# A change to a kernel

A Trainium2 kernel in Tile. Each change is traced through the code before it is run; then its result is given, and at the end why.

## The inputs

From the reference program:

~~~python
D_MODEL = 1024
BATCH = 1
SEQ = 1024
DEPTH = 1
HEAD_DIM = 64
FOX_HEADS = 8
NSA_HEADS = 8
NSA_KV_GROUPS = 2
NSA_REP = NSA_HEADS // NSA_KV_GROUPS
CMP_BLOCK = 32
CMP_STRIDE = 16
CMP_HIDDEN = 256
SLC_BLOCK = 64
SLC_TOPK = 16
WINDOW = 512
Q_BLOCK = 128
REL_BUCKETS = 32
REL_MAX_DIST = 128
D_FF = 4 * D_MODEL
RMS_EPS = 1e-6
NEG_INF = -1e30
FORCED_SCORE = 1e4
SCALE = HEAD_DIM ** -0.5
FOX_W = FOX_HEADS * HEAD_DIM
NSA_W = NSA_HEADS * HEAD_DIM
KV_W = NSA_KV_GROUPS * HEAD_DIM
IN_SPLITS = (FOX_W, FOX_W, FOX_W, FOX_HEADS,
             NSA_W, KV_W, KV_W, KV_W, KV_W, KV_W, KV_W, 3 * NSA_HEADS,
             D_MODEL, D_MODEL)
IN_WIDTH = sum(IN_SPLITS)
kernel_name = "hybrid_fox_nsa_gated_block"
_drawn_inputs = setup_inputs
def setup_inputs(seed: int = 0) -> dict:
    key = jax.random.key(seed)
    ks = jax.random.split(key, 20)
    def w(k, shape, fan_in):
        return jax.random.normal(k, shape, jnp.float32) * fan_in ** -0.5
    def gain(k, shape):
        return 1.0 + 0.05 * jax.random.normal(k, shape, jnp.float32)
    nrm = lambda k, shape: jax.random.normal(k, shape, jnp.float32)
    L = DEPTH
    return {
        "x": nrm(ks[0], (BATCH, SEQ, D_MODEL)),
        "rel_bias_table": 0.5 * nrm(ks[1], (REL_BUCKETS, NSA_HEADS)),
        "g_attn": gain(ks[2], (L, D_MODEL)),
        "w_in": w(ks[3], (L, D_MODEL, IN_WIDTH), D_MODEL),
        "b_forget": 3.0 + 0.5 * nrm(ks[4], (L, FOX_HEADS)),
        "cmp_pe_k": 0.5 * nrm(ks[5], (L, CMP_BLOCK, HEAD_DIM)),
        "cmp_w1_k": w(ks[6], (L, CMP_BLOCK * HEAD_DIM, CMP_HIDDEN), CMP_BLOCK * HEAD_DIM),
        "cmp_w2_k": w(ks[7], (L, CMP_HIDDEN, HEAD_DIM), CMP_HIDDEN),
        "cmp_pe_v": 0.5 * nrm(ks[8], (L, CMP_BLOCK, HEAD_DIM)),
        "cmp_w1_v": w(ks[9], (L, CMP_BLOCK * HEAD_DIM, CMP_HIDDEN), CMP_BLOCK * HEAD_DIM),
        "cmp_w2_v": w(ks[10], (L, CMP_HIDDEN, HEAD_DIM), CMP_HIDDEN),
        "w_br_fox": w(ks[11], (L, FOX_W, D_MODEL), FOX_W),
        "w_br_nsa": w(ks[12], (L, NSA_W, D_MODEL), NSA_W),
        "w_out": w(ks[13], (L, D_MODEL, D_MODEL), D_MODEL),
        "g_mlp": gain(ks[14], (L, D_MODEL)),
        "w_ff1": w(ks[15], (L, D_MODEL, D_FF), D_MODEL),
        "w_ff2": w(ks[16], (L, D_FF, D_MODEL), D_FF),
        "g_final": gain(ks[17], (D_MODEL,)),
    }
def setup_inputs(seed=0):
    import zlib
    import numpy as np
    out = dict(_drawn_inputs(seed))
    spreads = {}
    factors = {'g_attn': 3.498, 'cmp_pe_k': 7.772}
    for name, (base, spread) in spreads.items():
        noise = np.random.default_rng([zlib.crc32(name.encode()), seed]).standard_normal(out[name].shape)
        drawn = base * np.exp(spread * noise) if base else spread * noise
        out[name] = __import__('jax').numpy.asarray(drawn.astype(out[name].dtype))
    for name, factor in factors.items():
        out[name] = (out[name] * factor).astype(out[name].dtype)
    return out
~~~

## The kernel

This version passes the check below. Parts that the changes do not touch are left out, as marked.

~~~python
import math
from contextlib import ExitStack, nullcontext
import numpy as np
import concourse.bass as bass
import concourse.tile as tile
from concourse import mybir
from concourse.masks import make_identity
F32 = mybir.dt.float32
FR = mybir.dt.float32r
BF = mybir.dt.bfloat16
AF = mybir.ActivationFunctionType
OP = mybir.AluOpType
PSUM = bass.MemoryType.PSUM
DRAM = bass.MemoryType.DRAM
P = 128
T = 1024
D = 1024
NT = 8
H = 512
HD = 64
NH = 8
# ... lines 22 to 24 left out
CPAD = 64
# ... lines 26 to 28 left out
HUGE = 3.0e38
O_FQ, O_FK, O_FV, O_FL = 0, 512, 1024, 1536
O_NQ, O_KC, O_VC, O_KS, O_VS, O_KW, O_VW = 1544, 2056, 2184, 2312, 2440, 2568, 2696
O_NG, O_GA, O_GB = 2824, 2848, 3872
# ... lines 33 to 49 left out
class Steps:
    def __init__(self):
        self.steps, self.late, self.ws = [], [], []
    def add(self, cost, fn, w=None):
        if w is not None:
            self.ws.append((len(self.steps), w))
        self.steps.append((cost, fn))
        if cost:
            for e in self.late:
                e[0] -= cost
            while self.late and self.late[0][0] <= 0:
                _, c, f, w = self.late.pop(0)
                self.add(c, f, w)
    def after(self, wait, cost, fn, w=None):
        if self.late:
            wait = max(wait, self.late[-1][0])
        self.late.append([wait, cost, fn, w])
    def wait(self):
        return self.late[-1][0] if self.late else 0
    def flush(self):
        while self.late:
            _, c, f, w = self.late.pop(0)
            self.add(c, f, w)
def interleave(a, b, lead=1.0):
# ... lines 74 to 76 left out
    while i < len(a) or j < len(b):
        if j >= len(b) or (i < len(a) and ca / ta <= cb / tb * lead):
            ca += a[i][0]
            out.append(a[i])
            i += 1
        else:
            cb += b[j][0]
            out.append(b[j])
            j += 1
    return out
def run(steps):
    for _, f in steps:
# ... lines 89 to 94 stand in the diff
        self.w_in = a["w_in"]
        self.wq, self.seq, self.wpos, self.wloaded, self.wdone = [], [], {}, [], []
    def pools(self):
        tc, ctx = self.tc, self.ctx
        self.cp = ctx.enter_context(tc.tile_pool(name="const", bufs=1))
        self.small = ctx.enter_context(tc.tile_pool(name="small", bufs=2))
        self.dp = ctx.enter_context(tc.tile_pool(name="dram", bufs=1, space=DRAM))
        self.ps = ctx.enter_context(tc.tile_pool(name="ps", bufs=1, space=PSUM))
        self.wp = ctx.enter_context(tc.tile_pool(name="wp", bufs=2))
        self.big = ctx.enter_context(tc.tile_pool(name="big", bufs=4))
        self.accs = self.ps.tile([P, H], F32, tag="A", bufs=1, name="accs")
        self.an = 0
    def psS(self, name):
        return self.ps.tile([P, H], F32, tag="S", bufs=3, name=name)
    def psT(self, name):
# ... lines 110 to 113 left out
    def psP(self, name):
        return self.ps.tile([P, H], F32, tag="Pj", bufs=2, name=name)
    def mm(self, *a, **k):
        self.last = self.nc.tensor.matmul(*a, **k)
    def tr(self, *a, **k):
        self.last = self.nc.tensor.transpose(*a, **k)
    def wadd(self, parts, name, shape=(8, P), pool=None, gates=False, now=False):
        self.wq.append((parts, name, shape, pool, gates))
        if now:
            self.place(len(self.wq) - 1)
        return len(self.wq) - 1
    def place(self, w):
        if w not in self.wpos:
            self.wpos[w] = len(self.seq)
            self.seq.append(w)
    def commit(self, st):
        st.flush()
        for _, w in sorted(st.ws):
# ... lines 132 to 138 stand in the diff
            for sl, src in parts:
                self.nc.sync.dma_start(raw if sl is None else raw[:, :, sl], src)
            self.wloaded.append(raw)
    def wsplit(self, n):
        nc = self.nc
        while len(self.wdone) <= min(n, len(self.seq) - 1, self.wcap):
            m = len(self.wdone)
            _, name, shape, pool, gates = self.wq[self.seq[m]]
            raw = self.wloaded[m]
            if gates:
                st = self.wgate
                nc.scalar.copy(st[:, :, 0:32], raw)
                nc.vector.tensor_sub(st[:, :, 32:64], raw, st[:, :, 0:32].bitcast(F32))
                self.wdone.append((st, None))
                continue
            p, t, b = (pool() if callable(pool) else pool) or (self.wp, "w", self.SPL)
            th, tl = (t, t) if callable(pool) else (t + "h", t + "l")
            hi = p.tile([P, *shape], FR, tag=th, bufs=b, name=f"wh_{name}")
            lo = p.tile([P, *shape], FR, tag=tl, bufs=b, name=f"wl_{name}")
            nc.scalar.copy(hi, raw)
            nc.vector.tensor_sub(lo, raw, hi.bitcast(F32))
            self.wdone.append((hi, lo))
    RAW, SPL = 2, 3
    split = []
# ... lines 163 to 168 stand in the diff
        n = self.wpos[w]
        self.wload(n + 1)
        self.wsplit(n)
        self.wload(n + self.RAW)
        if ahead:
            if self.wq[w][1] in self.LATE and len(self.wdone) == n + 1:
                with self.tc.issue_after(self.split[1][0]), self.tc.issue_after(self.split[1][1]):
                    self.wsplit(n + 1)
            self.wsplit(n + 1)
            self.wload(n + 1 + self.RAW)
        return self.wdone[n]
    def wcols(self, c0, n=P):
        return self.w_in[:, c0:c0 + n].rearrange("(k p) c -> p k c", p=P)
# ... lines 182 to 187 left out
    def consts(self):
        nc, cp, a, tmp = self.nc, self.cp, self.a, self.att
        m = self.cmask = cp.tile([P, P], F32, name="cmask")
        nc.gpsimd.memset(m, 0.0)
        nc.gpsimd.affine_select(out=m, in_=m, compare_op=OP.is_ge, fill=BIG, base=0,
# ... lines 193 to 195 left out
        nc.gpsimd.affine_select(out=self.rv, in_=self.rv, compare_op=OP.is_ge, fill=0.0, base=-31,
                                pattern=[[0, 1]], channel_multiplier=1)
        rows = tmp.tile([32, P], F32, tag="ot", bufs=3, name="rows")
        nc.sync.dma_start(rows[0:16], a["cmp_pe_k"].rearrange("l (t s) d -> (l t) (s d)", s=2))
        nc.sync.dma_start(rows[16:32], a["cmp_pe_v"].rearrange("l (t s) d -> (l t) (s d)", s=2))
        pt = self.psA("rowsT")
        self.tr(pt[:, 0:32], rows, self.idn[:32, :32])
# ... lines 203 to 206 left out
    def rstd(self, xt, junk, name):
# ... lines 208 to 211 left out
        nc.scalar.activation(s, ss, AF.Sqrt, scale=1.0 / D, bias=self.eps)
        v = sp.tile([P, 1], F32, tag="v", name="v_" + name)
        nc.vector.tensor_scalar(v, ss, 1.0 / D, EPS, op0=OP.mult, op1=OP.add)
        return self.newton(s, v, name)
    def newton(self, s, v, name):
# ... lines 217 to 220 left out
        nc.vector.scalar_tensor_tensor(t, y, v, y, OP.mult, OP.mult)
        nc.vector.tensor_scalar(t, t, -0.5, 1.5, op0=OP.mult, op1=OP.add)
# ... lines 223 to 225 left out
    def big_tile(self, name, dtype=FR):
        return self.big.tile([P, 8, H], dtype, tag="big", name=name)
    def norm(self, x, y, g, junk, name):
        r = self.rstd(x, junk, name)
        for c in range(2):
            cs = slice(c * H, c * H + H)
            self.normed = self.nc.vector.scalar_tensor_tensor(y[c], x[:, cs], r, g[c], OP.mult, OP.mult).ins
    def turn_tile(self, y, half, j, name, psf=None):
        nc = self.nc
        hi, lo = self.hT[half]
# ... lines 236 to 244 left out
    def proj(self, st, n, half, name, done, psf=None, parts=1):
# ... lines 246 to 248 left out
        def part(q, i):
            hi, lo = self.wget(n, name not in self.LATE or half > 0 or i >= 4)
# ... lines 251 to 253 left out
            hh, hl = self.hT[half]
            ops = ((hi, hh), (hi, hl), (lo, hh)) if parts > 1 else ((lo, hh), (hi, hl), (hi, hh))
            mm = [(w, h, k) for w, h in ops for k in range(8)]
# ... lines 257 to 265 left out
    def proj_half(self, st, n, half, name, done, psf=None):
# ... lines 267 to 270 left out
    def phase_a(self, qs):
        nc, tc, x, fp = self.nc, self.tc, self.a["x"], self.att
        self.hT = [(self.big_tile(f"hTh{h}"), self.big_tile(f"hTl{h}")) for h in range(2)]
# ... lines 274 to 278 left out
        wz = fp.tile([P, H], BF, tag="vt", bufs=self.VT, name="wz")
        nc.vector.memset(wz, 0.0)
        xts = []
        def load(i):
            if i % 2 == 0:
                self.xt = fp.tile([P, 2, T], F32, tag="K", bufs=4, name=f"x_{i // 2}")
            nc.sync.dma_start(self.xt[:, i % 2], x[i * P:(i + 1) * P, :])
            xts.append(self.xt[:, i % 2])
        wps = self.psP("wps")
        for _ in range(self.WARM):
# ... lines 289 to 295 left out
        self.wgate = self.wp.tile([P, 8, P], FR, tag="wh", bufs=self.SPL, name="wh_g")
# ... lines 297 to 306 left out
        def split(steps, at):
            tot, c, k, out = sum(c for c, _ in steps), 0.0, 0, [[]]
            for e in steps:
                if k < len(at) and c >= at[k] * tot:
                    k += 1
                    out.append([])
                out[-1].append(e)
                c += e[0]
            return out
# ... lines 316 to 429 left out
        for half in range(2):
# ... lines 431 to 440 left out
        tb, oh, far = tmp[0:32, 0:NH], tmp[0:32, 8:138], tmp[0:32, 256:384]
# ... lines 442 to 450 left out
        u = fp.tile([8, 2048], F32, tag="V", bufs=2, name="u")
# ... lines 452 to 471 left out
    def q_pair(self, st, c0, name, out, bufs, psf=None):
        nc = self.nc
        n = self.wadd([(None, self.wcols(c0))], name)
        def done(half, ps):
            if half == 0:
                out["q"] = [self.att.tile([P, T], FR, tag="Q", bufs=bufs, name=f"Q{name}_{j}") for j in range(2)]
            c = slice(half * H, half * H + H)
            for j, q in enumerate(out["q"]):
                own = slice(64 * j, 64 * j + 64)
                oth = slice(64 - 64 * j, 128 - 64 * j)
                nc.scalar.activation(q[own, c], ps[own], AF.Copy, scale=-SCALE)
                nc.vector.scalar_tensor_tensor(q[oth, c], ps[own], -SCALE, q[own, c].bitcast(F32),
                                               OP.mult, OP.subtract)
        for half in range(2):
            self.proj_half(st, n, half, name, lambda ps, half=half: done(half, ps), psf)
    def k_pair(self, st, parts, name, alloc, late=None):
# ... lines 488 to 490 left out
        def done(half, ps):
            if half == 0:
                box["k"] = alloc()
            c = slice(half * H, half * H + H)
            for j, (kk, ll) in enumerate(box["k"]):
                own = slice(64 * j, 64 * j + 64)
                oth = slice(64 - 64 * j, 128 - 64 * j)
                nc.scalar.copy(kk[own, c], ps[own])
                nc.scalar.copy(kk[oth, c], ps[own])
                nc.vector.tensor_sub(ll[own, c], ps[own], kk[own, c].bitcast(F32))
                nc.gpsimd.tensor_scalar(ll[oth, c], ll[own, c].bitcast(F32), 1.0, 1.0, op0=OP.mult, op1=OP.mult)
        for half in range(2):
# ... lines 503 to 509 left out
    def v_pair(self, st, parts, name, out, bufs, psf=None, pool=None):
# ... lines 511 to 513 left out
        def done(half, ps):
            if half == 0:
                out["v"] = self.att.tile([P, NT, 2, P], FR, tag="V", bufs=bufs, name=f"V{name}")
            vt = self.att.tile([P, H], F32, tag="vt", bufs=self.VT, name=f"vt{name}{half}")
            nc.scalar.copy(vt, ps)
            box[half] = vt
# ... lines 520 to 528 left out
        for half in range(2):
# ... lines 530 to 534 left out
    def compress(self, st, c0, w1, w2, pecol, name, last):
# ... lines 536 to 540 left out
        def done(half, ps):
            if half == 0:
                box["eb"] = self.att.tile([P, 2, T], F32, tag="K", bufs=4, name=f"e_{name}")
                box["e"] = box["eb"][:, 0].rearrange("p (g m) -> p g m", g=2)
            pv = ps.rearrange("p (m s) -> p m s", s=2)
            for g in range(2):
                for s in range(2):
                    nc.scalar.copy(box["e"][64 * s:64 * s + 64, g, half * 256:half * 256 + 256],
                                   pv[64 * g:64 * g + 64, :, s])
# ... lines 550 to 592 left out
        for half in range(2):
            self.proj_half(st, n, half, name, lambda ps, half=half: done(half, ps))
        s1 = st[-1]
        s1.after(0, 0, lambda: blocks(0))
        for r in range(4):
            s1.after(s1.wait() + self.CW[0], 12 * 110, lambda r=r: mats(r), ns[r])
        s1.after(s1.wait() + self.CW[1], 2 * TR, turn)
        s1.after(s1.wait() + self.CW[1], 8 * 60, lambda: last(*box["hw"]))
# ... lines 601 to 635 left out
        def done(half, ps):
            s = self.att.tile([P, H], F32, tag="vt", bufs=self.VT, name=f"sg{c0}_{f}{half}")
            nc.scalar.activation(s, ps, AF.Tanh, scale=0.5)
            nc.gpsimd.tensor_scalar(s, s, 0.5, 0.5, op0=OP.mult, op1=OP.add)
            nc.sync.dma_start(dst[f * P:(f + 1) * P, half * H:(half + 1) * H], s)
        for half in range(2):
# ... lines 642 to 680 left out
        for x, (p, nm, _) in enumerate(rows):
# ... lines 682 to 684 left out
        for x, (p, _, gate) in enumerate(rows):
            self.scaled = nc.gpsimd.tensor_scalar(p, p, r[:, x:x + 1], 1.0 if gate is None else gate,
                                                  op0=OP.mult, op1=OP.mult).ins
    def turn(self, blocks, dst, name, fold=False):
# ... lines 689 to 702 left out
        src = pt[:, 0:n]
        if len(th.shape) == 3:
            src = src.rearrange("p (a b) -> p a b", b=th.shape[2])
        two = nc.scalar.copy(th, src).ins, nc.vector.tensor_sub(tl, src, th.bitcast(F32)).ins
        self.split = self.split + [two] * (len(self.split) < 2)
# ... lines 708 to 716 left out
        rows = slice(64 * js[0], 64 * js[-1] + 64)
# ... lines 718 to 720 left out
        on, c = self.on[q0 // H], slice(q0 % H, q0 % H + 256)
# ... lines 722 to 729 left out
        return self.att.tile([P, T], F32, tag="P1", bufs=2, name=name)
    def pv(self, chunks, acc_name, done, whole=False):
# ... lines 732 to 755 left out
        steps = []
# ... lines 757 to 772 left out
        rows, s1 = {}, []
# ... lines 774 to 802 left out
        blk = lambda x, t: rows[x][:, t * P:(t + 1) * P]
# ... lines 804 to 816 left out
        dst = self.of_d[h * HD:(h + 1) * HD, :]
        s2 = self.pv(chunks, f"f{h}_{g}", lambda acc: self.finish(acc, (j,), dst, g * 256, f"f{h}_{g}"))
        return s1, s2
    def nsa_unit(self, p, g, qf, ksf, kwf, vf):
        nc = self.nc
        g_ = p // 2
        rows, s1 = {}, []
# ... lines 824 to 838 left out
        def row(kind, j, x, w, tag, nm):
            if (kind, j, x) not in rows:
                rows[kind, j, x] = self.att.tile([P, w], F32, tag=tag, bufs=2, name=nm)
            return rows[kind, j, x]
        s1.append((0, load_bias))
        for j in range(2):
            h = 2 * p + j
            for x, i in enumerate((a, b)):
# ... lines 847 to 857 left out
                near = 0 if n <= H else min(e - CPAD for _, e in self.pieces(CPAD + n) if e - CPAD >= n - H)
                spans = [(0, CPAD, "c", lambda i=i, j=j: rows["wc"][:, j, 56 - 8 * i:56 - 8 * i + CPAD], dc)]
                if near:
                    spans.append((CPAD, CPAD + near, "s",
                                  lambda near=near, h=h: self.farb[:, h:h + 1].to_broadcast([P, near]), dp))
# ... lines 863 to 881 left out
        of = lambda x: (lambda acc: acc.rearrange("p (j x q) -> p j x q", j=2, x=2)[:, :, x])
        two = lambda t: t.rearrange("p (j q) -> p j q", j=2)
# ... lines 884 to 901 left out
        dst = None if (p, g) in self.KEEP else self.on_d[p * P:(p + 1) * P, :]
        s2 = self.pv(chunks, f"n{p}_{g}", lambda acc: self.finish(acc, (0, 1), dst, g * 256, f"n{p}_{g}"), True)
        return s1, s2
    KEEP = (3, 1), (3, 2)
    gorder = (3, 0, 2, 1)
    norder = (0, 3, 1, 2)
    def order(self, p):
        return self.norder
    LAT = 2000.0
    def attend(self, units, feed, holds=(), calls={}):
        cum = [0.0]
        for c, _ in feed:
# ... lines 914 to 923 left out
        def rate():
            done, lo, hi = cum[self.fed], 0.0, 1e9
            for t, kind, c in bounds:
                slope = (c - done) / max(t - self.att_ns, 500.0)
                if kind == 0 and c > done:
                    if slope > hi:
                        return hi
                    lo = max(lo, slope)
                elif kind == 1 and c >= done and t > self.att_ns:
                    if slope < lo:
                        return lo
                    hi = min(hi, slope)
# ... lines 936 to 953 left out
        def emit(steps):
            for e in steps:
# ... lines 956 to 961 left out
                if c:
                    trail.append((self.att_ns, self.last.ins))
                    self.ends = self.ends[-11:] + [self.last.ins]
                self.owed += c * rate()
                while free() and self.owed >= 0.5 * (cum[self.fed + 1] - cum[self.fed]):
                    one()
        prev, mark = [], 0.0
        for self.unit, (s1, s2, k) in enumerate(units + [([], [], len(feed))]):
            while self.fed < k:
# ... lines 971 to 973 left out
            while prev and free() and self.att_ns + cum[self.fed] - mark < (self.LAT if self.unit > 1 else self.LAT1):
                one()
            both = interleave(s1, prev, self.LEAD)
            at = max([i for i, x in enumerate(both) if any(x is y for y in s1)], default=-1) + 1
# ... lines 978 to 988 left out
    def attention(self):
# ... lines 990 to 994 left out
        def fox_qkv(st, p):
            out = {}
            def alloc():
                kt = [self.att.tile([P, 2, T], FR, tag="K", bufs=4, name=f"Kf{p}_{j}") for j in range(2)]
                out["k"] = [(x[:, 0], x[:, 1]) for x in kt]
                return out["k"]
            psf = self.psS if len(st) == 4 else None
            self.k_pair(st, [(None, self.wcols(O_FK + p * P))], f"fk{p}", alloc)
            self.q_pair(st, O_FQ + p * P, f"fq{p}", out, 4, psf)
            self.v_pair(st, [(None, self.wcols(O_FV + p * P))], f"fv{p}", out, 2, psf,
                        (lambda: (self.att, "PT", self.PTB)) if psf else None)
            return out
        qs4, f1 = [Steps() for _ in range(4)], Steps()
        self.early = {n: lambda: (self.att, "Q", 4) for n in ("fq0", "fv0")}
        self.gates(qs4)
        pairs = [fox_qkv(qs4, 0)]
        for st in qs4:
            self.commit(st)
        gl = [(O_GA, f, self.ga_d) for f in range(8)] + [(O_GB, f, self.gb_d) for f in range(8)]
        dl, holds = [0], []
        for p in range(1, 4):
            holds.append((len(f1.steps), 8 * (p - 1)))
            pairs.append(fox_qkv((f1,), p))
            f1.flush()
            dl.append(len(f1.steps))
# ... lines 1020 to 1026 stand in the diff
            out = kvs[g]
            def alloc():
                kst = self.att.tile([P, 2, CPAD + T], FR, tag="KS", bufs=1, name=f"ks{g}")
                kwt = self.att.tile([P, 2, T], FR, tag="KW", bufs=1, name=f"kw{g}")
                for x in range(2):
                    nc.gpsimd.tensor_scalar(kst[:, x, 0:CPAD], self.kcmp[:, g, x, :].bitcast(F32), 1.0, 1.0,
                                            op0=OP.mult, op1=OP.mult)
                out["ks"] = (kst[:, 0], kst[:, 1])
                out["kw"] = (kwt[:, 0], kwt[:, 1])
                return [(kst[:, 0, CPAD:], kst[:, 1, CPAD:]), out["kw"]]
            self.k_pair((st,), two(g, O_KS, O_KW), f"nk{g}", alloc, late)
        def nsa_v(st, g):
            self.v_pair((st,), two(g, O_VS, O_VW), f"nv{g}", kvs[g], 2)
        def nsa_q(st, p):
            out = {}
# ... lines 1042 to 1050 stand in the diff
        while len(gl) > self.NGATE:
            self.branch_gate((f2,), *gl.pop(0))
        nsa_v(f2, 1)
        nsa_q(f2, 2)
        f2.flush()
        late = []
        holds2.append((len(f2.steps), 7))
        nsa_k(f2, 1, late)
        f2.flush()
        for g in self.norder:
            due.append(late[g > 1])
        holds2.append((late[0] - 1, 8))
        nsa_q(f2, 3)
        f2.flush()
        due += [len(f2.steps)] * 4
        while len(gl) > self.HALVES:
            self.branch_gate((f2,), *gl.pop(0))
        fa, fb = Steps(), Steps()
        while gl:
            self.branch_gate((fa, fb), *gl.pop(0))
        f2.flush()
        base = len(f2.steps)
        f2.ws += [(base + i, w) for i, w in fa.ws]
        f2.steps += fa.steps
        f2.add(0, self.load_of)
        base = len(f2.steps)
        f2.ws += [(base + i, w) for i, w in fb.ws]
        f2.steps += fb.steps
        holds2.append((len(f2.steps), 9))
        f2.add(0, lambda: self.load_on(()))
        due[14] = len(f2.steps)
        base = len(f2.steps)
        self.branch_fox(f2)
        for n, at in enumerate(self.ON):
            at += base
            f2.ws = [(i + (i >= at), w) for i, w in f2.ws]
            f2.steps.insert(at, (0, lambda n=n: self.load_on((n,))))
        holds2.append((at, 13))
        self.commit(f2)
        self.commit(f2)
        with tc.tile_pool(name="fox", bufs=2) as fp:
            self.att = fp
            self.phase_a([st.steps for st in qs4])
            with tc.issue_after(self.turned[1]), tc.issue_after(self.last.ins):
                u = self.rel_tables()
            for q, st in enumerate(qs4[2:]):
                if q:
                    with tc.issue_after(self.logs):
                        self.rel_table_y(u)
# ... lines 1100 to 1106 stand in the diff
                for g in self.gorder:
                    units.append((*self.fox_unit(h, g, lambda o=o, j=j: o["q"][j], lambda o=o, j=j: o["k"][j],
                                                 lambda o=o: o["v"]), dl[h // 2]))
# ... lines 1110 to 1118 stand in the diff
                for g in self.order(p):
                    units.append((*self.nsa_unit(p, g, lambda j, o=o: o["q"][j], lambda kv=kv: kv["ks"],
                                                 lambda kv=kv: kv["kw"], lambda kv=kv: kv["v"]), due[len(units)]))
            self.WS, self.WV = 1.0, 1.0
            tail, k = 0.0, len(f2.steps)
            while tail < self.LEAVE:
                k -= 1
# ... lines 1126 to 1133 stand in the diff
    ON3 = 16
    FILL = {(2, 0): -9, (2, 1): -7, (3, 0): -5, (3, 1): -4}
    FST = 6
    def load_o(self, tiles, src, js, name):
        nc = self.nc
        for j in js:
            for half, t in enumerate(tiles):
                c = slice(0, H)
                if name == "on" and j == 3:
                    c = (slice(0, 256), slice(256, H))[half]
                raw = self.att.tile([P, H], F32, tag="vt", bufs=self.VT, name=f"or{name}{half}{j}")
                nc.sync.dma_start(raw[:, c], src[j * P:(j + 1) * P, half * H + c.start:half * H + c.stop])
                nc.scalar.copy(t[:, j, c], raw[:, c])
                nc.gpsimd.tensor_sub(t[:, 4 + j, c], raw[:, c], t[:, j, c].bitcast(F32))
# ... lines 1148 to 1151 left out
    def branch(self, st, wa, stage, name, of, done, wide=False):
        nc = self.nc
        ns = [self.wadd([(None, wa[:, f2 * 256:f2 * 256 + 256].rearrange("(k p) c -> p k c", p=P))],
                        f"br{name}{f2}", shape=(4, 256)) for f2 in range(4)]
        order = [(f, half) for f in range(8) for half in range(2)]
        if wide:
            order = [(f, half) for fs in (range(6), range(6, 8)) for half in (0, 1) for f in fs]
        for x, (f, half) in enumerate(order):
            n, fx, box = ns[f // 2], f % 2, {}
            def part(i, f=f, fx=fx, half=half, n=n, box=box, x=x):
                at = self.FILL.get((x, i), -1)
                with (self.tc.issue_after(self.ends[at]) if wide and x > 1 else nullcontext()):
                    part_(i, f, fx, half, n, box, x)
            def part_(i, f, fx, half, n, box, x):
                hi, lo = self.wget(n)
                if i == 0:
                    box["sg"] = stage(f, half)
                    psf = self.psS if wide and x % 5 > 1 else self.psP
                    box["ps"] = psf(f"br{name}{f}{half}")
                o = of()[half]
                mm = [(w, k + d) for ks in ((0, 1, 2), (3,)) for w, d in ((lo, 0), (hi, 4), (hi, 0))
                      for k in ks]
                for m in range(6 * i, 6 * i + 6):
                    w, k = mm[m]
                    self.mm(box["ps"], w[:, k % 4, fx * P:(fx + 1) * P], o[:, k],
                                     start=m == 0, stop=m == 11)
                if i == 1:
                    done(f, half, box["ps"], box["sg"])
            for i in range(2):
                st.add(6 * MM, lambda i=i, part=part: part(i), n)
    def branch_fox(self, st):
        nc = self.nc
        def done(f, half, ps, sg):
            nc.vector.tensor_mul(sg, ps, sg)
            nc.sync.dma_start(self.ga_d[f * P:(f + 1) * P, half * H:(half + 1) * H], sg)
# ... lines 1187 to 1189 left out
                sg = self.att.tile([P, H], F32, tag="vt", bufs=self.VT, name=f"msf{f}{half}")
# ... lines 1191 to 1198 left out
        self.of = [self.big_tile(f"of{half}") for half in range(2)]
        self.load_o(self.of, self.of_d, range(4), "of")
    def merge(self):
# ... lines 1202 to 1206 left out
        xp = self.o4 = self.ctx.enter_context(tc.tile_pool(name="o4", bufs=8))
# ... lines 1208 to 1210 left out
        def done(f, half, ps, sg):
            sg, pf = sg
            nc.vector.tensor_mul(sg, ps, sg)
            nc.vector.tensor_add(sg, sg, pf)
            if mrg[half] is None:
                mrg[half] = (hx_tile(f"mh{half}") if half else self.big_tile("mh0"), hx_tile(f"ml{half}"))
            th, tl = (t[:, f] for t in mrg[half])
            nc.scalar.copy(th, sg)
            nc.vector.tensor_sub(tl, sg, th.bitcast(F32))
# ... lines 1220 to 1244 left out
        def wpart(acc, xx, w, k0, t, first, last):
            hi, lo = self.wget(w)
# ... lines 1247 to 1251 left out
        def x1_done(i, ch, acc):
# ... lines 1253 to 1256 left out
            if ch == 1:
                nc.sync.dma_start(self.x1_d[i * P:(i + 1) * P, :], x)
                junk = dest("t1" if th else "b11", j, self.big_tile, whole=True)
                r = self.rstd(x.rearrange("p (a b) -> p a b", b=P), junk, f"m{i}")
                for c in range(2):
                    cs = slice(c * H, c * H + H)
                    nc.vector.scalar_tensor_tensor(x[:, cs], x[:, cs], r, gm[:, cs], OP.mult, OP.mult)
                ys[i] = [x[:, 0:H], x[:, H:D]]
        def wout(r):
# ... lines 1266 to 1268 left out
            def part(n, i):
                u, ch = blocks[n]
                mine = [x for x in range(8) if blocks[x][1] == ch]
                first, last = n == mine[0], n == mine[-1]
# ... lines 1273 to 1287 left out
        V = self.hv = {}
# ... lines 1289 to 1293 left out
        def dest(key, j, alloc, whole=False):
# ... lines 1295 to 1298 left out
        def split(key, j, src, alloc):
            hi, lo = dest(key, j, alloc)
            nc.scalar.copy(hi, src)
            self.tlast = nc.vector.tensor_sub(lo, src, hi.bitcast(F32)).ins
        def first_half(j, c):
            pv = turned(ys[j], c, f"m{j}")
            hi, lo = dest("b21" if c else "b11", j, self.big_tile)
# ... lines 1306 to 1312 left out
        def second_half(j, c):
            pv = turned(ys[4 + j], c, f"m{4 + j}")
            t1 = q(odd[:, j % 2])
            if c == 0:
                nc.vector.tensor_sub(t1, pv, bf[j][:, 0:4, :])
                split("t1", j, t1, self.big_tile)
                return
            two = xp.tile([P, 2, H], F32, tag="o", name=f"bt_{j}")
            b22, t2 = q(two[:, 0]), q(two[:, 1])
            nc.scalar.copy(b22, pv)
            nc.vector.tensor_sub(t2, b22, t1)
            split("t2", j, t2, self.big_tile)
            nc.vector.tensor_sub(t1, t2, bf[j][:, 0:4, :])
            split("t3", j, t1, hx_tile)
            nc.vector.tensor_sub(t2, bf[j][:, 4:8, :], t2)
            rest.append(lambda: (split("b22", j, b22, hx_tile), split("t4", j, t2, hx_tile)))
        rest = []
        def placed(at, extra, steps):
            for n, (c, f) in sorted([*zip(at, extra), *enumerate(steps)], key=lambda x: x[0]):
                if c:
                    with tc.issue_after(self.last.ins), tc.high_priority(offset=0 if n == int(n) else self.TP):
# ... lines 1334 to 1338 left out
        run(wout(0))
        self.wload(self.wpos[wo[1, *self.WO[1][-1]]])
# ... lines 1341 to 1353 left out
        done, self.defer = self.defer, None
        for u in range(self.LEADU):
            done[u, 0]()
        for u in range(self.LEADU):
            done[u, 1]()
            rest[u]()
    WOT = (0, 1, 4, 5), (2, 3), (6, 7)
    WO = ([(u, ch) for ch in range(2) for u in range(4)],
          [(3, 1), (2, 1), (3, 0), (2, 0), (1, 1), (1, 0), (0, 0), (0, 1)],
          [(0, 1), (0, 0), (1, 0), (1, 1), (2, 0), (2, 1), (3, 0), (3, 1)])
    AT1 = (6.1, 7.1, 8.1, 9.1, 10.1, 11.1)
    AT2 = (1.1, 3.1, 8.1, 9.1, 11.1, 12.1, 11.2, 13.2)
    AT3 = (12.1, 13.1, 14.1, 15.1, 13.2)
# ... lines 1367 to 1372 stand in the diff
    GROUP_OF = (0, 0, 1, 1, 2, 2, 3)
    def ff1_prepare(self):
        self.hid_d = self.dp.tile([self.NU, 7, P, H], F32, name="hid_d")
        self.raw1, self.wop, self.uns = {}, {}, {}
    def raw_half(self, u, x):
        if (u, x) not in self.raw1:
            if (u, x) == (1, 1):
                t = self.o4.tile([P, 8, P], F32, tag="p", bufs=2, name="w1_11")
            else:
# ... lines 1382 to 1386 left out
    def wsplit1(self, u, g):
# ... lines 1388 to 1392 left out
        if g == 0:
            src = self.raw_half(u, 0)
        elif g == 3:
            src = self.raw_half(u, 1)[:, 4:8]
        else:
            src = self.wsum(u)[g - 1]
        hi = self.wp.tile([P, n, P], FR, tag="wh", bufs=self.SPL, name=f"w1h{u}{g}")
        lo = self.wp.tile([P, n, P], FR, tag="wl", bufs=self.SPL, name=f"w1l{u}{g}")
        nc.scalar.copy(hi, src)
        nc.vector.tensor_sub(lo, src, hi.bitcast(F32))
        self.wop[u, g] = {k: (hi[:, 4 * i:4 * i + 4], lo[:, 4 * i:4 * i + 4]) for i, k in enumerate(keys)}
    def wsum(self, u):
        if u not in self.uns or "sums" not in self.uns[u]:
            e = self.nc.gpsimd if u > 1 else self.nc.vector
            a, b = self.raw_half(u, 0), self.raw_half(u, 1)
            p, q = (self.wp.tile([P, 8, P], F32, tag="wr", bufs=self.RAW, name=f"ss{x}_{u}") for x in range(2))
            with self.tc.issue_after(self.tlast) if u == 1 else nullcontext():
# ... lines 1410 to 1413 left out
            self.uns.setdefault(u, {})["sums"] = p, q
        return self.uns[u]["sums"]
    def ff1(self, u, i):
        wk, hk, bank = self.FIRST[i]
        U = self.uns.setdefault(u, {})
        def part(x):
            self.wsplit1(u, self.GROUP_OF[i])
            wh, wl = self.wop[u, self.GROUP_OF[i]][wk]
            h = self.hv[hk]
            fresh = x == 0 and i in (0, 1, 3)
            if fresh:
                alloc = {(2, 1): self.psX, (3, 0): self.psT, (3, 1): self.psT}
                U[bank] = alloc.get((u, i), self.psS if bank == "X" else self.psP)(f"f{bank}{u}{i}")
            w, hh = ((wl, h[:, 0:4]), (wh, h[:, 4:8]), (wh, h[:, 0:4]))[x]
            last = x == 2 and i in (1, 5, 6)
            for k in range(4):
                self.mm(U[bank], w[:, k, :], hh[:, k, :], start=fresh and k == 0, stop=last and k == 3,
                        skip_group_check=True)
# ... lines 1432 to 1440 left out
    def ff1_done(self, u, i):
        nc, fp, U = self.nc, self.o4, self.uns[u]
        def hq(n):
            both = ("h11", "h21"), ("h22", "s1"), ("s2", "s4"), ("s3", "h12")
            x, y = next(x for x in both if n in x)
            for v, w in both if u == self.NU - 1 else ((x, y),):
                if v + w not in U:
                    U[v + w] = fp.tile([P, 2, H], F32, tag="o", name=f"{v}{w}_{u}")
            U[n] = U[x + y][:, int(n == y)]
            return U[n]
        def out(n):
            nc.sync.dma_start(self.hid_d[u, self.HOPS.index(n)], U[n])
        def act(c, src=None):
            nc.scalar.activation(c, c if src is None else src, AF.Relu)
            nc.scalar.activation(c, c, AF.Square)
        def add(n, bank):
# ... lines 1457 to 1475 left out
            add_to("s1", nc.vector.tensor_add, "h21", "h22")
# ... lines 1477 to 1481 left out
            add_to("s4", nc.vector.tensor_sub, "h12", "s2")
    def hidden(self):
        order = [(u, i) for u in range(self.LEADU) for i in range(2, 7)]
        order += [(u, i) for u in range(self.LEADU, self.NU) for i in range(7)]
        need = [(u, self.GROUP_OF[i]) for u, i in order]
        gs = [g for n, g in enumerate(need) if n == 0 or need[n - 1] != g]
# ... lines 1488 to 1496 left out
    SECOND = (("h11", "w11", "X", (0, 0)), ("s1", "t1", "Z", (1, 1)), ("s2", "t2", "X", (0, 1)),
              ("s3", "t3", "X", (1, 1)), ("h22", "t4", "X", (1, 0)), ("s4", "w22", "Z", (0, 1)),
              ("h12", "w21", "W", (0, 0)))
    G = 4
    def output(self):
        nc, a, G = self.nc, self.a, self.G
# ... lines 1503 to 1505 left out
        W, ops, banks, box = {}, {}, {}, {"n": 0}
        def quadrant(c, k):
            x, y = int(k[1]) - 1, int(k[2]) - 1
            src = a["w_ff2"][c * G * 256:(c + 1) * G * 256, y * H:(y + 1) * H]
            return src.rearrange("(u x p) c -> x p u c", x=2, p=P)[x]
        def load(c, k):
            if c < nch and (c, k) not in W:
                W[c, k] = []
                for q in range(G // 2):
                    tag, b = ("p", 2) if k == "w12" else ("o", 8)
                    t = self.o4.tile([P, 2, H], F32, tag=tag, bufs=b, name=f"{k}_{c}{q}")
                    nc.sync.dma_start(t, quadrant(c, k)[:, 2 * q:2 * q + 2])
                    W[c, k].append(t)
# ... lines 1519 to 1534 left out
        def operand(name, parts):
# ... lines 1536 to 1538 left out
            for q in range(G // 2):
                s = slice(2 * q, 2 * q + 2)
                src = parts(q)
# ... lines 1542 to 1544 left out
        def prep(n):
# ... lines 1546 to 1548 left out
            hk, wk = self.SECOND[i][:2]
# ... lines 1550 to 1553 left out
            if n == 0:
                src = quadrant(c, wk)
# ... lines 1556 to 1560 left out
        two = [self.psT, self.psT, self.psP, self.psP]
# ... lines 1562 to 1629 left out
            x = self.wp.tile([P, D], F32, tag=tag, bufs=self.RAW if tag == "wr" else self.SPL, name=f"x2_{i}")
# ... lines 1631 to 1696 left out
~~~

## The check

Each version is built for the chip and then run in the instruction-level simulator with its race detector on. The run must end, and the outputs must be finite and agree with the reference within bounds. A version can fail by a data race, a semaphore race, a deadlock, NaN or inf, wrong values, a read of memory that it has not written, or a refusal by the build. The simulator fills memory that was never written with NaN and refuses most reads of bytes that still belong to an earlier tile. Tile gives a tile its slot at its first write; tiles of one tag take their slots in the order in which the code first writes them, while other ready work may be reordered; a deadlock over slots is found when the kernel is built.

## Change 1, to the kernel above

~~~diff
--- before.py
+++ after.py
@@ -89,6 +89,11 @@
         f()
 MM = 216.0
 TR = 108.0
+class Homes:
+    def __init__(self, near, far, tags):
+        self.near, self.far, self.tags = near, far, tags
+    def tile(self, shape, dtype, tag, **k):
+        return (self.near if tag in self.tags else self.far).tile(shape, dtype, tag=tag, **k)
 class Kernel:
     def __init__(self, ctx, tc, a, out):
         self.ctx, self.tc, self.nc, self.a, self.out = ctx, tc, tc.nc, a, out
@@ -132,7 +137,7 @@
             self.place(w)
         return st.steps
     def wload(self, n):
-        while len(self.wloaded) <= min(n, len(self.seq) - 1):
+        while len(self.wloaded) <= min(n, len(self.seq) - 1, self.lcap):
             parts, name, shape, _, gates = self.wq[self.seq[len(self.wloaded)]]
             p, t, b = self.early.get(name, lambda: (self.wp, "wr", self.RAW))()
             raw = p.tile([P, 8, 32] if gates else [P, *shape], F32, tag=t, bufs=b, name=f"wr_{name}")
@@ -163,6 +168,7 @@
     LATE = ("fq1",)
     early = {}
     wcap = 3
+    lcap = 1 << 30
     VT, VTN = 2, 3
     PTB = 4
     def wget(self, w, ahead=True):
@@ -1020,7 +1026,8 @@
         holds.append((len(f1.steps), 24))
         self.compress_kv((f1,), lambda: self.branch_gate((f1,), *gl.pop(0)))
         self.commit(f1)
-        f0, f2, kvs, qs = Steps(), Steps(), [{}, {}], []
+        gu = [(gl.pop(0), gl.pop(0)) for _ in range(self.GU)]
+        f0, f0q, f2, kvs, qs = Steps(), Steps(), Steps(), [{}, {}], []
         two = lambda g, c0, c1: [(slice(0, HD), self.wcols(c0 + g * HD, HD)),
                                  (slice(HD, P), self.wcols(c1 + g * HD, HD))]
         def nsa_k(st, g, late=None):
@@ -1042,9 +1049,11 @@
             self.q_pair((st,), O_NQ + p * P, f"nq{p}", out, 4, None if p else self.psS)
             qs.append(out)
         nsa_k(f0, 0)
-        nsa_q(f0, 0)
         nsa_v(f0, 0)
         self.commit(f0)
+        lcap = len(self.seq) - 1
+        nsa_q(f0q, 0)
+        self.commit(f0q)
         nsa_q(f2, 1)
         f2.flush()
         due, holds2 = [0] * 4 + [len(f2.steps)] * 4, []
@@ -1100,7 +1109,7 @@
                 for n, (_, f) in enumerate(st.steps):
                     with tc.issue_after(self.last.ins) if n else nullcontext():
                         f()
-                self.wcap = 1 << 30
+                self.lcap = self.wcap = lcap
             units = []
             for h in range(NH):
                 o, j = pairs[h // 2], h % 2
@@ -1110,9 +1119,15 @@
             self.DM = {k: 6000.0 for k in dl[2:3]}
             self.attend(units, f1.steps, holds)
             self.DM = {}
-        with tc.tile_pool(name="nsa", bufs=2) as np_:
+        with tc.tile_pool(name="nsa", bufs=2) as np_, ExitStack() as ctx_pool:
             self.att, self.VT, self.PTB = np_, self.VTN, 3
-            run(f0.steps)
+            with tc.tile_pool(name="sums", bufs=1) as sp_:
+                run(f0.steps)
+                self.h_sums(sp_)
+                self.gate_pairs(gu, sp_)
+            far = ctx_pool.enter_context(tc.tile_pool(name="rows", bufs=2))
+            self.att = Homes(np_, far, ("KS", "KW", "Q", "V", "vt"))
+            run(f0q.steps)
             units = []
             for p in range(NH // 2):
                 o, kv = qs[p], kvs[p // 2]
@@ -1126,8 +1141,9 @@
                 tail += f2.steps[k][0]
             self.attend(units, f2.steps[:k], holds2, {self.ON3: lambda: self.load_on((3,))})
             run(f2.steps[k:])
+    GU = 6
     NGATE = 7
-    HALVES = 3
+    HALVES = 2
     CW = 3000, 2000
     LEAVE = 7000.0
     ON = 9, 17, 25
@@ -1367,6 +1383,148 @@
     TP = 0
     LEADU = 4
     NU = NFF // 2
+    PAIR_OF = (0, 0, 1, 2, 3, 1, 3)
+    def h_sums(self, pool):
+        nc = self.nc
+        V, GP = nc.vector, nc.gpsimd
+        (h0, l0), (h1, l1) = self.hT
+        blk = lambda t, n: t[:, 4 * n:4 * n + 4]
+        B = {"b11": (blk(h0, 0), blk(l0, 0)), "b21": (blk(h0, 1), blk(l0, 1)),
+             "b12": (blk(h1, 0), blk(l1, 0)), "b22": (blk(h1, 1), blk(l1, 1))}
+        for k in ("t1", "t2", "t3", "t4"):
+            B[k] = tuple(pool.tile([P, 4, H], FR, tag=k + x, name=f"h{k}{x}") for x in "hl")
+        self.hb = B
+        f = lambda k, x, s: B[k][x][:, s].bitcast(F32)
+        raw = {}
+        def alloc(c):
+            if c:
+                t = self.att.tile([P, 4, H], F32, tag="V", bufs=2, name="hraw")
+                raw["t1", c], raw["t2", c] = t[:, 0:2], t[:, 2:4]
+            for k in ("t1", "t2", "t3", "t4"):
+                if (k, c) not in raw:
+                    raw[k, c] = self.att.tile([P, 2, H], F32, tag="Q", bufs=4, name=f"hraw{k}{c}")
+        def split(k, c):
+            s = slice(2 * c, 2 * c + 2)
+            nc.scalar.copy(B[k][0][:, s], raw[k, c])
+            V.tensor_sub(B[k][1][:, s], raw[k, c], f(k, 0, s))
+        for c in range(2):
+            s = slice(2 * c, 2 * c + 2)
+            if c == 0:
+                alloc(0)
+            else:
+                split("t2", 0)
+                split("t1", 0)
+                split("t3", 0)
+                GP.tensor_add(raw["t4", 0], raw["t4", 0], f("b21", 1, slice(0, 2)))
+                alloc(1)
+            t1, t2, t3, t4 = (raw[k, c] for k in ("t1", "t2", "t3", "t4"))
+            GP.tensor_sub(t3, f("b22", 0, s), f("b12", 0, s))
+            GP.tensor_add(t3, t3, f("b22", 1, s))
+            GP.tensor_sub(t3, t3, f("b12", 1, s))
+            V.tensor_sub(t1, f("b12", 0, s), f("b11", 0, s))
+            V.tensor_add(t1, t1, f("b12", 1, s))
+            V.tensor_sub(t1, t1, f("b11", 1, s))
+            V.tensor_sub(t2, f("b22", 0, s), t1)
+            V.tensor_add(t2, t2, f("b22", 1, s))
+            V.tensor_sub(t4, f("b21", 0, s), t2)
+        split("t2", 1)
+        split("t1", 1)
+        split("t3", 1)
+        GP.tensor_add(raw["t4", 1], raw["t4", 1], f("b21", 1, slice(2, 4)))
+        split("t4", 0)
+        split("t4", 1)
+    def gate_pairs(self, units, pool):
+        nc, V = self.nc, self.nc.vector
+        raws, ops, U = {}, {}, [{} for _ in units]
+        def load(u):
+            if u >= len(units) or u in raws:
+                return
+            raws[u] = []
+            for x, (c0, f, _) in enumerate(units[u]):
+                p, tag, b = (self.att, "Q", 4) if u % 2 else (self.wp, "wr", self.RAW)
+                t = p.tile([P, 8, P], F32, tag=tag, bufs=b, name=f"gp{u}{x}")
+                nc.sync.dma_start(t, self.wcols(c0 + f * P))
+                raws[u].append(t)
+        def split(u, g):
+            if (u, g) in ops:
+                return
+            if g:
+                split(u, 0)
+            a, b = raws[u]
+            if g and "s1" not in U[u]:
+                s = U[u]["s1"] = pool.tile([P, 4, P], F32, tag="s1", name=f"gs{u}")
+                V.tensor_add(s, b[:, 0:4], b[:, 4:8])
+                V.tensor_sub(b[:, 0:4], a[:, 0:4], b[:, 0:4])
+                V.tensor_sub(a[:, 0:4], s, a[:, 0:4])
+                V.tensor_sub(a[:, 4:8], a[:, 4:8], a[:, 0:4])
+            src = (a, a, U[u].get("s1"), b)[g]
+            n = 4 if g == 2 else 8
+            hi = self.wp.tile([P, n, P], FR, tag="wh", bufs=self.SPL, name=f"gph{u}{g}")
+            lo = self.wp.tile([P, n, P], FR, tag="wl", bufs=self.SPL, name=f"gpl{u}{g}")
+            nc.scalar.copy(hi, src)
+            V.tensor_sub(lo, src, hi.bitcast(F32))
+            ops[u, g] = hi, lo
+        def out(t, u, x, half):
+            _, f, dst = units[u][x]
+            nc.gpsimd.tensor_scalar(t, t, 0.5, 0.5, op0=OP.mult, op1=OP.add)
+            nc.sync.dma_start(dst[f * P:(f + 1) * P, half * H:(half + 1) * H], t)
+        def tanh(t, src):
+            nc.scalar.activation(t, src, AF.Tanh, scale=0.5)
+        def done(u, i):
+            G = U[u]
+            if i in (0, 6):
+                t = G["c", i] = self.att.tile([P, H], F32, tag="vt", bufs=self.VT, name=f"gv{u}{i}")
+            if i == 2:
+                G["two"] = self.att.tile([P, 2, H], F32, tag="V", bufs=2, name=f"gw{u}")
+            if i == 0:
+                nc.scalar.copy(t, G["X"])
+            elif i == 1:
+                t = G["c", 0]
+                V.tensor_add(t, G["W"], t)
+                tanh(t, t)
+                out(t, u, 0, 0)
+            elif i in (2, 3):
+                nc.scalar.copy(G["two"][:, i - 2], G["XZ"[i - 2]])
+            elif i in (4, 5):
+                t = G["two"][:, 5 - i]
+                V.tensor_add(t, G["XZ"[i - 4]], t)
+                tanh(t, t)
+                out(t, u, 5 - i, 1)
+            else:
+                tanh(t, G["X"])
+                out(t, u, 1, 0)
+        order = [(u, i) for u in range(2) for i in range(2)] + [(u, i) for u in range(2) for i in range(2, 7)]
+        order += [(u, i) for u in range(2, len(units)) for i in range(7)]
+        need = [(u, self.PAIR_OF[i]) for u, i in order]
+        gs = [g for n, g in enumerate(need) if n == 0 or need[n - 1] != g]
+        load(0)
+        load(1)
+        k = -1
+        for n, (u, i) in enumerate(order):
+            if n == 0 or need[n] != need[n - 1]:
+                k += 1
+            for v, g in gs[k:k + 3]:
+                load(v)
+                split(v, g)
+            if i == 5:
+                load(u + 2)
+                if u == len(units) - 1:
+                    self.lcap = self.wcap = 1 << 30
+                    self.wload(len(self.wloaded) + 1)
+            wk, hk, bank = self.FIRST[i]
+            g = self.PAIR_OF[i]
+            c = 4 * (wk in ("a12", "s4", "a22"))
+            wh, wl = (t[:, c:c + 4] for t in ops[u, g])
+            hh, hl = self.hb[hk]
+            fresh = i in (0, 1, 3)
+            if fresh:
+                U[u][bank] = {"X": self.psS, "W": self.psP, "Z": self.psT}[bank](f"g{bank}{u}")
+            for x, (w, h) in enumerate(((wl, hh), (wh, hl), (wh, hh))):
+                with self.tc.issue_after(self.last.ins):
+                    for j in range(4):
+                        self.mm(U[u][bank], w[:, j, :], h[:, j, :], start=fresh and x + j == 0,
+                                stop=x == 2 and i in (1, 5, 6) and j == 3, skip_group_check=True)
+            done(u, i)
     FIRST = (("a11", "b11", "X"), ("a12", "b21", "W"), ("s2", "t2", "X"), ("s1", "t1", "Z"),
              ("s3", "t3", "X"), ("s4", "b22", "Z"), ("a22", "t4", "X"))
     GROUPS = (("a11", "a12"), ("s2", "s1"), ("s3", "s4"), ("a22",))
~~~

### Trace

1. The diff, hunk by hunk.
- `Homes` forwards `tile` to pool `near` or `far` by tag.
- `wload` gains the bound `self.lcap`, default `1 << 30`.
- In `attention`, `gu` pops 12 gates into 6 pairs. `nsa_q(…, 0)` moves from `f0` to `f0q`, and a local `lcap` is taken between the two commits.
- After phase A both caps become `lcap`.
- The nsa phase opens `sums` (bufs=1) inside `nsa`, runs `f0`, `h_sums` and `gate_pairs`, closes `sums`, opens `rows`, and then runs `f0q`.
- `HALVES` goes from 3 to 2, and `GU = 6`.
- The new methods touch tags t1h to t4l, s1, Q, V, vt, wr, wh and wl, and the PSUM homes psS, psP and psT.

2. Weight queue. Could the cap starve `wget`? `lcap = len(self.seq) - 1` is taken after `commit(f0)`, so the last `f0` weight has index `lcap`. `min(n, len(self.seq) - 1, self.wcap)` still lets it be split. `nq0` has index `lcap + 1` and is used only in `run(f0q.steps)`. By then unit 5 at i=5 has run `self.lcap = self.wcap = 1 << 30`. The call `wload(len(wloaded)+1)` loads two raws. They go to the two wr slots of unit 4, whose last reads were its splits. That ordering is sound.

3. Algebra of the products. With a = first f block and b = second, `s = b0+b4` is S1. `b0 = a0-b0` is S3, `a0 = s-a0` is S2, and `a4 = a4-a0` is S4. `split(u, 0)` comes first, so the raw a11 and a12 are taken before they are overwritten. Group indices: i=0 and 1 read group 0 at c=0 and c=4; i=2 reads group 1 at 0; i=3 reads group 2; i=4 reads group 3 at 0; i=5 reads group 1 at 4; i=6 reads group 3 at 4. All of these match `FIRST`.

4. Algebra of the h side. t1 = b12-b11, t2 = b22-t1, t3 = b22-b12, t4 = b21-t2, with the lo parts added as well. t4 gets its b21 lo from the later GpSimd add, before `split("t4", …)`. Bank X is P1, then +P6, then +P7, then +a22·t4, which is C21. C11 = X after i=0 plus W. C22 = `two[:,1]` (P5) plus X after i=4. C12 = `two[:,0]` (U2) plus Z after i=5. The `out` arguments (0,0), (1,1), (0,1) and (1,0) agree with these.

5. wh/wl slots, 3 each. k=0 takes (0,0), (1,0) and (0,1). k=1 adds (0,2) after (0,0) is used up. k=2 adds (0,3) after (1,0). At k=5, before i=5 of unit 0, (1,1) is allocated while (0,1) and (0,3) still have readers. Is that a deadlock? (0,2) had its only reader at i=3, so one slot is in the free pool. k=6 adds (1,2) once (0,1) is read out at i=5. A middle trip, k=16 (unit 2, i=5): (2,1) and (2,3) are live, (2,2) is free, and (3,0) fits. From i=3 on, the last unit only drains. No cycle arises with a free-pool allocator.

6. Q, V, vt, s1. In `h_sums`, c=0 fills four Q slots. `split` of t2, t1 and t3 frees three, and c=1 takes two more, with t1 and t2 in one V slot. The other V slot holds nv0. Each `gw{u}` lives from i=2 to i=5, one unit at a time. s1 of unit 1 is written at k=5, after the read in split(0,2) at k=1. raws of odd units use two of four Q slots and are split out before the next pair loads.

7. PSUM. X, W and Z are separate bank-sized tiles. `start` is true only on the first matmul of i=0, 1 and 3, so the later matmuls of a bank add to it. The Trainium skill's PSUM page allows a synchronised read of a partial sum in mid group. GpSimd instructions touch only SBUF tiles: `out` acts on t after the Tanh, and `GP.tensor_sub` acts on hT and raw. These operands are legal.

8. Gate count. 16 gates exist, and `compress_kv` pops some in left-out lines. 12 more go to `gu`, and the rest are taken by the final loop. With at most four popped earlier, the pops succeed. The deciding lines are left out.

9. Homes and nesting. Every printed `self.att.tile` call gives a `tag=`. KS, KW, Q, V and vt stay in `nsa`, where ks0, kw0 and nv0 already live. `ctx_pool` exits before `np_`. Stack order holds.

10. Space while `sums` is open. Are all of these pools live together? `big`, `wp` and `const` belong to the whole kernel, `nsa` encloses `sums`, and hT fills `big`. Bytes per partition:
- `big`: [P,8,H] is 16384, times 4 = 65536.
- `wp`: wr 2×4096, wh 3×4096, wl 3×4096 = 32768.
- `nsa`: KS 2×1088×4 = 8704; KW 8192; Q 4×4096 = 16384; V 2×8192 = 16384; vt 3×2048 = 6144. Sum 55808.
- `sums`: eight tiles [P,4,H] of 8192 = 65536, plus s1 at 2048 = 67584.

The total is 65536+32768+55808+67584 = 221696 bytes, or 216.5 KiB, before `const` (cmask, idn, kcmp, farb and more) and `small`.

11. Against the limit. The Trainium skill's SBUF page gives 224 KiB active and about 208 KiB usable after the 16 KiB descriptor scratch, so 212992 bytes. The printed tiles alone exceed that by 8704 bytes. Could some not count? Q reaches 4 slots in `h_sums` itself through `bufs=4`. V holds nv0 while hraw is written, at bufs=2. vt has `VTN = 3`. All of wr, wh and wl are used in `gate_pairs`. Nothing drops out. If the scratch were not reserved, at most 7680 bytes would remain for const and small. The kernel's set-up lines that might show this are left out.

12. Calibration from the old code. The printed fox-phase tags are Q 16, K 32, V 16, vt 4, P1 8 and, taking PT at the 4 KiB its early weight use needs, PT 16 KiB. With 96 KiB of big and wp they come to 188 KiB before the other tags, so this sum does not settle the limit.

13. Weighing. Data flow, algebra, slots and PSUM groups close. The one standing fault is the space of `sums` on top of `nsa`, `big` and `wp`. It is met at build time, before any schedule matters. The forecast is a refusal for lack of SBUF. The doubt is whether the scratch is really reserved in this set-up. Were it not, the riskiest access would be the (1,1) split at k=5, closed by the slot that (0,2) frees after i=3.

Verdict before the run: the build refuses it (chance of passing: 42 in 100).

### Result

The version passed the check.

## Why change 1 passed

A near version deadlocked:

~~~text
DeadlockException: Deadlock detected!
Tile gp01_4310 (needed by I-4311, InstDMACopy from kernel.py::1432) is waiting for a slot of tag 'wr' of pool 'wp' (bufs=2); all of that tag's slots are held by gp00_4308, wr_nq0_4037.
Tile gp50_4816 (needed by I-4817, InstDMACopy from kernel.py::1432) is waiting for a slot of tag 'Q' of pool 'nsa' (bufs=4); all of that tag's slots are held by gp10_4312, gp11_4314, gp30_4550, gp31_4552.
Tile ks1_7193 (needed by I-7195, InstTensorScalarPtr from kernel.py::1039) is waiting for a slot of tag 'KS' of pool 'nsa' (bufs=1); all of that tag's slots are held by ks0_4150.
[cut]
~~~

From that version to this one (the hunks that bear on the fault; 2 others are left out):

~~~diff
--- before.py
+++ after.py
@@ -1110,5 +1110,5 @@
                     with tc.issue_after(self.last.ins) if n else nullcontext():
                         f()
-                self.wcap = 1 << 30
+                self.lcap = self.wcap = lcap
             units = []
             for h in range(NH):
@@ -1122,5 +1122,4 @@
         with tc.tile_pool(name="nsa", bufs=2) as np_, ExitStack() as ctx_pool:
             self.att, self.VT, self.PTB = np_, self.VTN, 3
-            self.lcap = self.wcap = lcap
             with tc.tile_pool(name="sums", bufs=1) as sp_:
                 run(f0.steps)
~~~

The easiest break was the raw weight queue. `wp` has two `wr` slots (`RAW, SPL = 2, 3`), and `gate_pairs` needs both for each even unit. A queued weight loaded early but not split until `run(f0q.steps)` takes one of them for good.

`wget` prefetches with `self.wload(n + 1 + self.RAW)`, three places past the current weight. Take m as the last weight of `f1`. Then m+1 is nk0, m+2 is nv0 (index `lcap`) and m+3 is nq0. So the step of `f1` that uses m reaches nq0 while the fox attention is still being written.

The near version left `lcap` at `1 << 30` until the nsa pool opened, too late. Its message says so: gp01 waits for `wr`, held by gp00 and `wr_nq0_4037`. Group 0 copies gp00 alone, but its later reads, in the sums of `split(0, 1)`, also need gp01, so gp00 keeps its slot until gp01 is loaded. nq0 is split only after the gates, so the cycle closes. The waits on `Q` and `KS` likely follow from it.

Here `self.lcap = self.wcap = lcap` stands before `self.attend(units, f1.steps, holds)`, and `wload` stops at nv0. The caps are lifted at i == 5 of the last unit, once unit 4's raws are split. The rule comes from the code and the message. The two hunks left out are not shown, so nothing is claimed about them.

On a chip. No chip run of this version is shown, and a pass in the simulator leaves that open.

The trace in hindsight. Step 11 went wrong: "The printed tiles alone exceed that by 8704 bytes." The sum of 221696 recounts correctly, but it was held against 212992, the skill page's usable figure. The build accepted the kernel, so here the result and that figure disagree. Likely the 16 KiB scratch is not taken from this kernel's space, leaving 7680 bytes under 229376 for `const` and `small`. No printed line proves that. Step 12's fox-phase sum of about 188 KiB stops before the other tags, so it cannot choose between the two limits. Step 11 had named the open doubt, and the verdict should have stayed with it.

Step 2 asked whether the cap starves `wget` and where the raws loaded after the cap is lifted go. It never asked what `f1` prefetches before the gates run. `self.wload(n + 1 + self.RAW)` against the queue order nk0, nv0, nq0, and the place where the caps are set, would have shown why the cap matters. Steps 3 to 7 recount correctly. Step 13 named the (1,1) split as the riskiest access instead of the `wr` slots.

To carry over. When code borrows the slots of a prefetching queue, count how far the phase before it prefetches, and check that the cap is set before that phase and lifted only after the borrowed tiles are read. Be slow to forecast a refusal from a sum that lies between the usable figure and the full 224 KiB while the set-up lines that might show whether the scratch is taken are left out.
